# A change to a kernel

A Trainium2 kernel in raw Bass. Each change is traced through the code before it is run; then its result is given, and at the end why.

## The inputs

From the reference program:

~~~python
D_MODEL = 1024
BATCH = 1
SEQ = 256
DEPTH = 2
D_MIX = D_MODEL
POOL_WIDTH = D_MIX // 4
POOL_WINDOWS = (2, 4, 8, 16)
POOL_GROUP = POOL_WIDTH // len(POOL_WINDOWS)
QK_NOPE = 128
QK_ROPE = 64
V_HEAD = 128
ATTN_WIDTH = D_MIX - POOL_WIDTH
N_HEADS = ATTN_WIDTH // V_HEAD
Q_LORA = 384
KV_LORA = 256
IN_WIDTH = POOL_WIDTH + Q_LORA + KV_LORA + QK_ROPE
ROPE_THETA = 10000.0
Q_BLOCK = 128
N_EXPERTS = 64
TOP_K = 8
N_GROUPS = 8
TOPK_GROUPS = 4
D_EXPERT = D_MODEL // 4
ROUTED_SCALE = 2.5
DISPATCH_BLOCK = 256
DEEPNORM_ALPHA = (2.0 * DEPTH) ** 0.25
DEEPNORM_BETA = (8.0 * DEPTH) ** -0.25
LN_EPS = 1e-5
RMS_EPS = 1e-6
kernel_name = "hybrid_pool_mla_moe_deepnorm_adaln"
_drawn_inputs = setup_inputs
def setup_inputs(seed: int = 0) -> dict:
    key = jax.random.key(seed)
    ks = jax.random.split(key, 26)
    L, D, E, F = DEPTH, D_MODEL, N_EXPERTS, D_EXPERT
    def nrm(k, shape, scale):
        return jax.random.normal(k, shape, jnp.float32) * scale
    return {
        "x": nrm(ks[0], (BATCH, SEQ, D), 1.0),
        "c": nrm(ks[1], (BATCH, D), 1.0),
        "positions": (jnp.arange(SEQ, dtype=jnp.int32)[None, :]
                      + jax.random.randint(ks[2], (BATCH, 1), 0, 4096, dtype=jnp.int32)),
        "w_ada": nrm(ks[3], (L, D, 6 * D), D ** -0.5),
        "b_ada": nrm(ks[4], (L, 6 * D), 0.01),
        "w_in": nrm(ks[5], (L, D, IN_WIDTH), D ** -0.5),
        "q_norm_g": 1.0 + nrm(ks[6], (L, Q_LORA), 0.01),
        "kv_norm_g": 1.0 + nrm(ks[7], (L, KV_LORA), 0.01),
        "w_uq": nrm(ks[8], (L, Q_LORA, N_HEADS * (QK_NOPE + QK_ROPE)), Q_LORA ** -0.5),
        "w_ukv": nrm(ks[9], (L, KV_LORA, N_HEADS * (QK_NOPE + V_HEAD)), KV_LORA ** -0.5),
        "w_pool": nrm(ks[10], (L, len(POOL_WINDOWS), POOL_GROUP, POOL_GROUP), POOL_GROUP ** -0.5),
        "pool_scale": 1.0 + nrm(ks[11], (L, POOL_WIDTH), 0.1),
        "w_out": nrm(ks[12], (L, D_MIX, D), DEEPNORM_BETA * D_MIX ** -0.5),
        "ln1_g": 1.0 + nrm(ks[13], (L, D), 0.01),
        "ln1_b": nrm(ks[14], (L, D), 0.01),
        "w_router": nrm(ks[15], (L, D, E), D ** -0.5),
        "router_bias": nrm(ks[16], (L, E), 0.01),
        "w_exp_gate": nrm(ks[17], (L, E, D, F), D ** -0.5),
        "w_exp_up": nrm(ks[18], (L, E, D, F), D ** -0.5),
        "w_exp_down": nrm(ks[19], (L, E, F, D), DEEPNORM_BETA * F ** -0.5),
        "w_sh_gate": nrm(ks[20], (L, D, F), D ** -0.5),
        "w_sh_up": nrm(ks[21], (L, D, F), D ** -0.5),
        "w_sh_down": nrm(ks[22], (L, F, D), DEEPNORM_BETA * F ** -0.5),
        "ln2_g": 1.0 + nrm(ks[23], (L, D), 0.01),
        "ln2_b": nrm(ks[24], (L, D), 0.01),
    }
def setup_inputs(seed=0):
    import zlib
    import numpy as np
    out = dict(_drawn_inputs(seed))
    spreads = {}
    factors = {'q_norm_g': 7.072, 'kv_norm_g': 4.11}
    for name, (base, spread) in spreads.items():
        noise = np.random.default_rng([zlib.crc32(name.encode()), seed]).standard_normal(out[name].shape)
        drawn = base * np.exp(spread * noise) if base else spread * noise
        out[name] = __import__('jax').numpy.asarray(drawn.astype(out[name].dtype))
    for name, factor in factors.items():
        out[name] = (out[name] * factor).astype(out[name].dtype)
    return out
~~~

## The kernel

This version passes the check below. Parts that the changes do not touch are left out, as marked.

~~~python
from contextlib import ExitStack
import numpy as np
import concourse.bass as bass
from concourse import mybir
P = 128
F32 = mybir.dt.float32
F32R = mybir.dt.float32r
I32 = mybir.dt.int32
ALU = mybir.AluOpType
ACT = mybir.ActivationFunctionType
AX_X = mybir.AxisListType.X
NT = 2
T = NT * P
D = 1024
KT = D // P
L = 2
assert L == 2
WINDOWS = (2, 4, 8, 16)
POOL = 256
QL, KVL, ROPE, NOPE, VH = 384, 256, 64, 128, 128
HALF = ROPE // 2
H = 6
INW = POOL + QL + KVL + ROPE
HW = INW // 2
QW = NOPE + ROPE
E, NG, TOPG, TOPK = 64, 8, 4, 8
F = 256
FT = F // P
PAIR_UNIT = P // 2
QUAD_UNIT = P // 4
CYCLE = 8
CYCLES = E // CYCLE
ROUNDS = 3
RING = 4
ALPHA = (2.0 * L) ** 0.25
LN_EPS, RMS_EPS = 1e-5, 1e-6
ROUTED = 2.5
SCALE = float(QW) ** -0.5
NEG = -1e30
ADA_W = 2048
ADA_PARTS = 6 * D // ADA_W
ADA_BUFS = 4
ADA_USES = ADA_PARTS * KT // ADA_BUFS
TWO_PI_PARTS = (6.28125, 0.0019350051879882812, 3.0199159819567396e-07)
MAGIC = 12582912.0
SLOT_W = 3 * KT * F
DVE_LINKS = 92
B0 = 1
MAXB = B0 + L * CYCLES * (2 * (T // PAIR_UNIT) + T // QUAD_UNIT)
C_ID = 0
C_GATE = C_ID + P
C_MASK = C_GATE + NT * 4
C_UP = C_MASK + 3 * P
C_ONE = C_UP + P
C_IOTA = C_ONE + P
C_FREQ = C_IOTA + PAIR_UNIT
C_LT = C_FREQ + HALF
C_KEY = C_LT + NG * NG
C_KEYC = C_KEY + E
C_NUM = C_KEYC + 1
C_ORDER = C_NUM + 1
C_WEIGHT = C_ORDER + E
C_STEP = C_WEIGHT + E
C_N = C_STEP + T // QUAD_UNIT
def shape_constants():
# ... lines 66 to 82 left out
    c[:, C_WEIGHT:C_WEIGHT + E] = np.tile([1.0] * 4 + [2.0] * 4, CYCLES)[None, :]
# ... lines 84 to 102 left out
def decoder_trunk(nc, x, c, positions, w_ada, b_ada, w_in, q_norm_g, kv_norm_g, w_uq, w_ukv, w_pool,
                  pool_scale, w_out, ln1_g, ln1_b, w_router, router_bias, w_exp_gate, w_exp_up,
                  w_exp_down, w_sh_gate, w_sh_up, w_sh_down, ln2_g, ln2_b, consts_dram, band_dram, out):
    mod_dram = nc.dram_tensor("mod_rows", (L, 6 * D), F32, kind="Internal").ap()
    ds = bass.ds
    with ExitStack() as ctx:
        ctx.enter_context(nc.allow_non_contiguous_dma(reason="short vectors laid on partitions"))
        def sb(name, cols, dt=F32, rows=P):
            return ctx.enter_context(nc.sbuf_tensor(name, [rows, cols], dt))
        def sem(name):
            return ctx.enter_context(nc.semaphore(name))
        ring = sb("ring", RING * SLOT_W)
        w1 = sb("w1", KT * D)
        w2 = sb("w2", 4560)
        scat = ctx.enter_context(nc.sbuf_tensor("scat", [P, T + 2 * D], F32R))
        router_sb = sb("router_sb", KT * E)
        x_sb = sb("x_sb", NT * D)
        xT = sb("xT", KT * T)
# ... lines 121 to 133 left out
        win3 = w1[:, 0:KT * INW].rearrange("p (k n) -> p k n", k=KT)
# ... lines 135 to 138 left out
        ident = const[:, C_ID:C_ID + P]
# ... lines 140 to 143 left out
        def gate_w(s):
            return ring[:, s * SLOT_W:s * SLOT_W + KT * F].rearrange("p (k f) -> p k f", k=KT)
        def up_w(s):
            return ring[:, s * SLOT_W + KT * F:s * SLOT_W + 2 * KT * F].rearrange("p (k f) -> p k f", k=KT)
        def down_w(s):
            return ring[:, s * SLOT_W + 2 * KT * F:(s + 1) * SLOT_W].rearrange("p (k d) -> p k d", k=FT)
        def gate_up(s):
            return ring[:, s * SLOT_W:s * SLOT_W + 2 * KT * F].rearrange("p (q k f) -> p q k f", q=2, k=KT)
# ... lines 152 to 156 left out
        def carve(n):
            at[0] += n
            return ring[:, at[0] - n:at[0]]
# ... lines 160 to 178 left out
        PT = temp[:, 768:1536].rearrange("p (b n) -> p b n", b=2)
        junk = temp[:, 1536:1536 + QL]
        mt = [0]
        def moe(n):
            mt[0] += n
            return w2[:, mt[0] - n:mt[0]]
        h2p = moe(NT * D).rearrange("p (j d) -> p j d", j=NT)
        hTb = moe(KT * P).rearrange("p (k n) -> p k n", k=KT)
        ST = scat[:, 0:T]
        y_hi, y_lo = scat[:, T:T + D], scat[:, T + D:]
        S = moe(NT * P).rearrange("p (j n) -> p j n", j=NT)
        sil = moe(F)
        mid = moe(F)
        midT = moe(FT * P).rearrange("p (k n) -> p k n", k=FT)
        R = moe(NT * E).rearrange("p (j e) -> p j e", j=NT)
        G = moe(NT * E).rearrange("p (j e) -> p j e", j=NT)
        Rc = moe(NT * 4).rearrange("p (j g) -> p j g", j=NT)
        Gc = const[:, C_GATE:C_GATE + NT * 4].rearrange("p (j g) -> p j g", j=NT)
        TW = P + NT * 4
        ident_gates = const[:, C_ID:C_ID + TW]
        gslot = moe(1)
        sel = moe(NT * E).rearrange("p (j e) -> p j e", j=NT)
        shmid = hTb[:, 0:4, :].rearrange("p k n -> p (k n)").rearrange("p (k t) -> p k t", k=FT)
        rbias = moe(E)
        assert mt[0] <= 4560
        shsil = temp[:, 1536:2048]
        def rt(i, n=NT * E):
            return temp[:, i:i + n]
# ... lines 207 to 248 left out
        ps = ctx.enter_context(nc.psum_tensor("ps", [P, 8, 512], F32))
        acc3 = ps[:, 0:4, :].rearrange("p (j h) n -> p j h n", j=NT)
        MOD_BANK = (7, 4, 7)
        B_F, B_T, B_0, B_1 = 4, 5, 6, 7
# ... lines 253 to 255 left out
        lat_ready krp_ready band_in tm_done tm_ready lat_done latT_ready krT_done krT_ready vec_in wpool_in pool_done
        pool_ready w2_in jobs_done jobsA_ready jobsD_ready qr_ready qrT_done qrT_ready scores_done s_ready
        exp_ready probs_ready pT_done PT_ready pv_done pv_ready wout_in mix_done rows1_in rows2_in ln_stats
        ln_std folded fold_link x1_ready x2_ready h2_ready h2T_done h2T_ready router_in rbias_in logits_done esc_ready sh_up_done
        shsil_ready shmid_ready sel_ready sh_gate_done rank_done table_ready rg_ready
        sh_landed gu_half_done S_ready gath_done hT_ready gu_done sil_ready mid_ready midT_done midT_ready down_done
        ST_done ST_ready y0_ready y1_ready scat_done sh_free out_done ang_ready hi_ready y_free count_ready key_ready place_ready order_done gc_ready rc_ready pro_link
        dve_link waits_passed dist_ready""".split()
        s = {n: sem(n) for n in names}
        ada_landed = [sem(f"ada_landed{i}") for i in range(ADA_BUFS)]
        ada_used = [sem(f"ada_used{i}") for i in range(ADA_BUFS)]
        gu_landed = [[sem(f"gu_landed{half}_{i}") for i in range(RING // 2)] for half in range(2)]
        down_landed = [sem(f"down_landed{i}") for i in range(RING // 2)]
        def passed(eng):
            eng.sem_inc(s["waits_passed"], 1)
        def btab_value(eng, r):
            return eng.value_load(btab[0:1, ds(r, 1)], min_val=B0, max_val=MAXB)
        def blocks(eng, r):
            begin = btab_value(eng, r)
            return begin, btab_value(eng, r + 1)
        def placed(eng, place):
            return eng.value_load(otab[0:1, ds(place, 1)], min_val=0, max_val=E - 1)
        block = ctx.enter_context(nc.Block())
        def start_counts(eng, counts="", twice="", ones=()):
            for n in counts.split():
                eng.sem_inc(s[n], B0)
            for n in twice.split():
                eng.sem_inc(s[n], 2 * B0)
            for one in ones:
                eng.sem_inc(one, 1)
        @block.sync
        def _(sp):
# ... lines 288 to 291 left out
            def ada_tiles(l, first, end):
                for t in range(first, end):
                    part, kt = divmod(t, KT)
                    sp.wait_ge(ada_used[t % ADA_BUFS], l * ADA_USES + t // ADA_BUFS + 1)
                    src = w_ada[ds(l, 1), kt * P:(kt + 1) * P, part * ADA_W:(part + 1) * ADA_W]
                    sp.dma_start(ada[t % ADA_BUFS], src.rearrange("a p (g n) -> p (a g) n", g=4)).then_inc(ada_landed[t % ADA_BUFS], 16)
            def ada_bias(l, part):
                src = b_ada[ds(l, 1), part * ADA_W:(part + 1) * ADA_W]
                for g in range(4):
                    sp.dma_start(mod_bias[part][32 * g:32 * g + 32, :],
                                 src[:, g * 512:(g + 1) * 512].to_broadcast([32, 512])).then_inc(s["bias_in"], 16)
            def store_mod(l, part):
                sp.wait_ge(s["mod_val_ready"], l * 3 + part + 1)
                dst = mod_dram[ds(l, 1), part * ADA_W:(part + 1) * ADA_W].rearrange("a (g n) -> (a g) n", g=4)
                sp.dma_start(dst, mod_val[part][0:P:32, :]).then_inc(s["mod_written"], 16)
                sp.wait_ge(s["mod_written"], (l * 2 + part) * 16)
            def lay(w, l):
                return w[ds(l, 1)]
            def load_gate_up(l, half, slots, experts):
                kts = slice(half * KT // 2, (half + 1) * KT // 2)
                for slot, e in zip(slots, experts):
                    for dst, w in ((gate_w, w_exp_gate), (up_w, w_exp_up)):
                        src = w[ds(l, 1), ds(e, 1)].rearrange("a b (p k) f -> p (a b k) f", k=KT)
                        sp.dma_start(dst(slot)[:, kts, :], src[:, kts, :]).then_inc(gu_landed[half][slot // 2], 16)
            def load_down(l, slots, experts):
                for slot, e in zip(slots, experts):
                    sp.dma_start(down_w(slot), w_exp_down[ds(l, 1), ds(e, 1)].rearrange("a b (k p) d -> p (a b k) d", p=P)).then_inc(down_landed[slot // 2], 16)
            def row(dst, src, sm_):
                sp.dma_start(dst, src.to_broadcast([P, D])).then_inc(sm_, 16)
            def load_w_in(l):
                sp.dma_start(win3, lay(w_in, l).rearrange("a (k p) n -> p (a k) n", p=P)).then_inc(s["win_in"], 16)
            load_w_in(0)
            sp.wait_ge(s["table_ready"], 1)
            with sp.Fori(0, L) as l:
                def mod_row(dst, m, sm_):
                    row(dst, mod_dram[ds(l, 1), m * D:(m + 1) * D], sm_)
                sp.wait_ge(s["sh_free"], l + 1)
                ada_bias(l, 0)
                used = btab_value(sp, CYCLES * ROUNDS)
                sp.wait_ge(s["gu_done"], used)
                passed(sp)
                ada_tiles(l, 0, 2)
                sp.wait_ge(s["down_done"], used * 2)
                passed(sp)
                ada_tiles(l, 2, 4)
                ada_tiles(l, 4, 8)
                sp.wait_ge(s["layer_ready"], l + 1)
                ada_bias(l, 1)
                ada_bias(l, 2)
                sp.dma_start(colv[:, 0:3], lay(q_norm_g, l).rearrange("a (k p) -> p (a k)", p=P)).then_inc(s["vec_in"], 16)
                sp.dma_start(colv[:, 3:5], lay(kv_norm_g, l).rearrange("a (k p) -> p (a k)", p=P)).then_inc(s["vec_in"], 16)
                sp.dma_start(colv[:, 5:7], lay(pool_scale, l).rearrange("a (k p) -> p (a k)", p=P)).then_inc(s["vec_in"], 16)
                ada_tiles(l, 8, 16)
                sp.dma_start(band_sb, band_dram).then_inc(s["band_in"], 16)
# ... lines 346 to 366 left out
                sp.wait_ge(s["pv_ready"], (l + 1) * H)
                sp.dma_start(gate_w(3), lay(w_sh_gate, l).rearrange("a (p k) f -> p (a k) f", k=KT)).then_inc(s["sh_landed"], 16)
                sp.dma_start(up_w(3), lay(w_sh_up, l).rearrange("a (p k) f -> p (a k) f", k=KT)).then_inc(s["sh_landed"], 16)
                sp.dma_start(down_w(3), lay(w_sh_down, l).rearrange("a (k p) d -> p (a k) d", p=P)).then_inc(s["sh_landed"], 16)
                for half in range(2):
                    load_gate_up(l, half, (2,), (2,))
                load_down(l, (2,), (2,))
                sp.wait_ge(s["mix_done"], (l + 1) * NT * 2)
                passed(sp)
                with sp.If(l < L - 1):
                    load_w_in(L - 1)
                sp.wait_ge(s["x1_ready"], l + 1)
                mod_row(g_row, 5, s["rows2_in"])
                row(lng_row, lay(ln2_g, l), s["rows2_in"])
                row(lnb_row, lay(ln2_b, l), s["rows2_in"])
                sp.wait_ge(s["sh_up_done"], l + 1)
                passed(sp)
                for half in range(2):
# ... lines 385 to 410 left out
            for j in range(NT):
                sp.wait_ge(s["x2_ready"], (L - 1) * NT + j + 1)
                sp.dma_start(out[0, j * P:(j + 1) * P, :], x3[:, j, :]).then_inc(s["out_done"], 16)
            sp.wait_ge(s["out_done"], NT * 16)
        @block.tensor
        def _(pe):
            mm = nc.tensor.matmul
            tr = nc.tensor.transpose
            start_counts(pe, "gu_half_done gu_done midT_done ST_done scat_done", "gath_done down_done",
                         [s["sh_free"], *ada_used])
            pe.wait_ge(s["consts_in"], 16)
            pe.wait_ge(s["c_in"], 16)
            tr(ps[:, 4, 0:KT], c8, ident[0:KT, 0:KT]).then_inc(s["cT_done"], 1)
            pe.wait_ge(s["c32_ready"], 1)
            def modulation(l, part, kts=range(KT)):
                for kt in kts:
                    t = part * KT + kt
                    pe.wait_ge(ada_landed[t % ADA_BUFS], (l * ADA_USES + t // ADA_BUFS + 1) * 16)
                    passed(pe)
                    for g in range(4):
                        last = mm(ps[32 * g:32 * g + 32, MOD_BANK[part], :], c32v[:, kt, :], ada[t % ADA_BUFS][:, g, :],
                                  start=kt == 0, stop=kt == KT - 1)
                    last.then_inc(ada_used[t % ADA_BUFS], 1)
            with pe.Fori(0, L) as l:
# ... lines 435 to 440 left out
                for kt in range(KT):
# ... lines 442 to 446 left out
                    if kt % 2:
                        last.then_inc(s["xT_done"], 1)
                pe.wait_ge(s["win_in"], (l + 1) * 16)
                for kt in range(KT):
                    pe.wait_ge(s["xT_ready"], l * KT + kt + 1)
                    for j in range(NT):
                        for half in range(2):
                            last = mm(ps[:, 2 * j + half, 0:HW], xT3[:, kt, j * P:(j + 1) * P],
                                      win3[:, kt, half * HW:(half + 1) * HW], start=kt == 0, stop=kt == KT - 1)
# ... lines 456 to 493 left out
                def job_bank(n):
                    if n in (6, 7):
                        pe.wait_ge(s["jobsD_ready"], l * 2 + n - 5)
                    elif n >= 8:
                        pe.wait_ge(s["jobsA_ready"], l * 10 + n - 7)
                    return ps[:, 2 + n % 6, :]
# ... lines 500 to 549 left out
                def turn_probs(h):
                    pe.wait_ge(s["probs_ready"], l * H + h + 1)
                    for i in range(3):
                        last = tr(ps[:, h, i * P:(i + 1) * P], sP[:, h % 2, i * P:(i + 1) * P], ident)
                    last.then_inc(s["pT_done"], 1)
# ... lines 555 to 592 left out
                def shared(w, bank, f):
                    for kt in range(KT):
                        last = mm(ps[:, bank, f * T:(f + 1) * T], w[:, kt, f * P:(f + 1) * P], xT3[:, kt, :],
                                  start=kt == 0, stop=kt == KT - 1)
                    return last
# ... lines 598 to 618 left out
                            last = mm(acc3[:, j, half, :], shmid[:, f, j * P:(j + 1) * P],
                                      down_w(3)[:, f, half * 512:(half + 1) * 512], start=f == 0, stop=f == FT - 1)
                last.then_inc(s["sh_free"], 1)
                def gather(b, half, quarters=(0, 1)):
                    for kt in range(4 * half + 2 * quarters[0], 4 * half + 2 * quarters[-1] + 2):
                        for j in range(NT):
                            last = mm(ps[:, B_0 + half, (kt % 4) * P:(kt % 4 + 1) * P], h2p[:, j, kt * P:(kt + 1) * P],
                                      S[:, j, :], start=j == 0, stop=j == NT - 1)
                    if quarters[-1] == 1:
                        last.then_inc(s["gath_done"], 1)
                def turned(b):
                    for j in range(NT):
                        last = mm(ps[:, B_T, j * TW:(j + 1) * TW], S[:, j, :],
                                  ident_gates, start=True, stop=True)
                    last.then_inc(s["ST_done"], 1)
                pe.wait_ge(s["table_ready"], l + 2)
                pe.wait_ge(s["shmid_ready"], l + 1)
                passed(pe)
                b0 = pe.value_load(btab[0:1, 0:1], min_val=B0, max_val=MAXB)
                pe.wait_ge(s["S_ready"], b0 + l + 1)
                gather(b0, 0)
                turned(b0)
                gather(b0, 1)
                with pe.Fori(0, CYCLES) as i:
                    end = btab_value(pe, i * ROUNDS)
                    for rd, slots in enumerate(((0, 1), (2, 3), (0, 1, 2, 3))):
# ... lines 645 to 651 left out
                        with pe.Fori(begin, end) as b:
# ... lines 653 to 655 left out
                            for kt in range(KT):
# ... lines 657 to 661 left out
                                for g, k in enumerate(slots):
                                    last = mm(ps[unit * g:unit * g + unit, B_F, :].rearrange("p (q f) -> p q f", q=2),
                                              hTb[:, kt, unit * g:unit * g + unit], gate_up(k)[:, :, kt, :],
                                              start=kt == 0, stop=kt == KT - 1)
                            last.then_inc(s["gu_done"], 1)
                            pe.wait_ge(s["S_ready"], b + l + 2)
                            gather(b + 1, 0, (0,))
                            pe.wait_ge(s["mid_ready"], b + 1)
                            pe.wait_ge(s["ST_ready"], b + l + 1)
                            for f in range(FT):
                                last = tr(ps[:, B_T, f * P:(f + 1) * P], mid[:, f * P:(f + 1) * P], ident)
                            last.then_inc(s["midT_done"], 1)
                            gather(b + 1, 0, (1,))
                            def down(half, bank):
                                for f in range(FT):
                                    for g, k in enumerate(slots):
                                        last = mm(ps[unit * g:unit * g + unit, bank, :], midT[:, f, unit * g:unit * g + unit],
                                                  down_w(k)[:, f, half * 512:(half + 1) * 512], start=f == 0, stop=f == FT - 1)
                                last.then_inc(s["down_done"], 1)
                            for q in halves:
                                pe.wait_ge(down_landed[q], loads * 32)
                            passed(pe)
                            pe.wait_ge(s["midT_ready"], b + 1)
                            down(0, B_1)
                            turned(b + 1)
                            down(1, B_F)
                            pe.wait_ge(s["y0_ready"], b + 1)
                            gather(b + 1, 1)
                            for half in range(2):
                                if half == 1:
                                    pe.wait_ge(s["y1_ready"], b + 1)
                                for j in range(NT):
                                    for part in (y_hi, y_lo):
                                        last = mm(acc3[:, j, half, :], ST[:, j * P:(j + 1) * P],
                                                  part[:, half * 512:(half + 1) * 512], start=False, stop=True,
                                                  skip_group_check=True)
                            last.then_inc(s["scat_done"], 1)
                last = btab_value(pe, CYCLES * ROUNDS)
                pe.wait_ge(s["hT_ready"], (last + l + 1) * 2)
        @block.scalar
        def _(act):
            fn = nc.scalar.activation
            start_counts(act, "sil_ready", "hT_ready")
            act.wait_ge(s["cT_done"], 1)
            fn(c32v, ps[:, 4, 0:KT].unsqueeze(2).to_broadcast([P, KT, 32]), ACT.Silu).then_inc(s["c32_ready"], 1)
            act.wait_ge(s["ang_ready"], 1)
            fn(sinv, ang, ACT.Sin)
            fn(cosv, red, ACT.Sin).then_inc(s["rope_ready"], 1)
            with act.Fori(0, L) as l:
                act.wait_ge(s["modl_ready"], l + 1)
# ... lines 712 to 747 left out
                def exps(h):
                    act.wait_ge(s["s_ready"], l * H + h + 1)
                    fn(sP[:, h % 2, 0:P], sP[:, h % 2, 0:P], ACT.Exp, scale=SCALE, bias=nmx[:, h, 0:1], accum_out=sm[:, h, 0:1])
                    fn(sP[:, h % 2, P:3 * P], sP[:, h % 2, P:3 * P], ACT.Exp, scale=SCALE, bias=nmx[:, h, 1:2],
                       accum_out=sm[:, h, 1:2]).then_inc(s["exp_ready"], 1)
                def mixed(h):
                    act.wait_ge(s["pv_done"], l * H + h + 1)
                    fn(xT3[:, 2 + h, :], ps[:, h, 0:T], ACT.Copy).then_inc(s["pv_ready"], 1)
# ... lines 756 to 766 left out
                def norm(which):
                    for j in range(NT):
                        count = (2 * l + which) * NT + j + 1
                        act.wait_ge(s["ln_stats"], count)
                        fn(std[:, j:j + 1], mv[:, j, 1:2], ACT.Sqrt, bias=eps_ln).then_inc(s["ln_std"], 1)
                norm(0)
                for b in range(4):
                    act.wait_ge(s["h2T_done"], l * 4 + b + 1)
                    fn(xT3[:, 2 * b:2 * b + 2, :], ps[:, 4 + b, :].rearrange("p (k t) -> p k t", k=2), ACT.Copy).then_inc(s["h2T_ready"], 1)
                act.wait_ge(s["x1_ready"], l + 1)
                act.wait_ge(s["logits_done"], l + 1)
                fn(score.rearrange("p j e -> p (j e)"), ps[:, 4, 0:NT * E], ACT.Exp, scale=-1.0).then_inc(s["esc_ready"], 1)
                act.wait_ge(s["sh_gate_done"], l + 1)
                fn(shsil, ps[:, 5, :], ACT.Silu).then_inc(s["shsil_ready"], 1)
                def gathered(b, half):
                    act.wait_ge(s["gath_done"], (b + l) * 2 + half + 1)
                    fn(hTb[:, 4 * half:4 * half + 4, :], ps[:, B_0 + half, :].rearrange("p (k n) -> p k n", k=4), ACT.Copy).then_inc(s["hT_ready"], 1)
                act.wait_ge(s["table_ready"], l + 2)
                passed(act)
                b0 = act.value_load(btab[0:1, 0:1], min_val=B0, max_val=MAXB)
                gathered(b0, 0)
                gathered(b0, 1)
                with act.Fori(0, CYCLES * ROUNDS) as r:
                    begin, end = blocks(act, r)
                    with act.Fori(begin, end) as b:
                        act.wait_ge(s["gu_done"], b + 1)
                        act.wait_ge(s["mid_ready"], b)
                        fn(sil, ps[:, B_F, 0:F], ACT.Silu).then_inc(s["sil_ready"], 1)
                        gathered(b + 1, 0)
                        gathered(b + 1, 1)
                norm(1)
        @block.gpsimd
        def _(pool):
            eng = nc.gpsimd
            start_counts(pool, "S_ready rc_ready dist_ready")
            eng.memset(eps_ln, LN_EPS)
            eng.memset(eps_rms, RMS_EPS).then_inc(s["eps_set"], 1)
            pool.wait_ge(s["consts_in"], 16)
            with pool.Fori(0, L) as l:
                def one_hot(count, n):
                    shape = [P, NT, n, P // n]
                    iota = const[:, C_IOTA:C_IOTA + P // n].unsqueeze(1).unsqueeze(1).to_broadcast(shape)
                    eng.tensor_tensor(S.rearrange("p j (g n) -> p j g n", g=n), iota,
                                      Rc[:, :, 0:n].unsqueeze(3).to_broadcast(shape), ALU.subtract).then_inc(s["dist_ready"], 1)
                    pool.wait_ge(s["dist_ready"], count)
                    passed(pool)
                    return eng.tensor_scalar(S, S, 0.0, None, ALU.is_equal)
                product = hTb.rearrange("p k n -> p (k n)")
                pool.wait_ge(s["rows1_in"], (l + 1) * 80)
                pool.wait_ge(s["jobs_done"], (l + 1) * 12)
                passed(pool)
                eng.tensor_tensor(product, lnb_row, sc_row, ALU.mult).then_inc(s["fold_link"], 1)
                pool.wait_ge(s["fold_link"], l + 1)
                passed(pool)
                eng.tensor_tensor(sh_row, sh_row, product, ALU.add)
                eng.tensor_tensor(sc_row, sc_row, lng_row, ALU.mult).then_inc(s["folded"], 1)
                pool.wait_ge(s["table_ready"], l + 2)
                passed(pool)
                with pool.Fori(0, CYCLES) as i:
                    end = btab_value(pool, i * ROUNDS)
                    for rd in range(ROUNDS):
                        begin, end = end, btab_value(pool, i * ROUNDS + rd + 1)
                        copies = l * (CYCLES * ROUNDS) + i * ROUNDS + rd
                        experts = [placed(pool, i * CYCLE + 2 * rd + g) for g in range(2 if rd < 2 else 4)]
                        pool.wait_ge(s["ST_done"], begin + l)
                        pool.wait_ge(s["rc_ready"], copies + begin)
                        passed(pool)
                        width = 4 // len(experts)
                        for g, e in enumerate(experts):
                            cols = slice(g * width, (g + 1) * width)
                            eng.tensor_copy(Gc[:, :, cols], G[:, :, ds(e, 1)].to_broadcast([P, NT, width]))
                            last = eng.tensor_copy(Rc[:, :, g:g + 1], R[:, :, ds(e, 1)])
                        last.then_inc(s["rc_ready"], 1)
                        with pool.Fori(begin, end) as b:
                            pool.wait_ge(s["rc_ready"], copies + 1 + b)
                            pool.wait_ge(s["gath_done"], (b + l) * 2)
                            one_hot(b + l + 1, len(experts)).then_inc(s["S_ready"], 1)
                            eng.tensor_scalar(Rc[:, :, 0:len(experts)], Rc[:, :, 0:len(experts)], -float(width * QUAD_UNIT), None, ALU.add).then_inc(s["rc_ready"], 1)
                last = btab_value(pool, CYCLES * ROUNDS)
                pool.wait_ge(s["rc_ready"], (l + 1) * (CYCLES * ROUNDS) + last)
                pool.wait_ge(s["gath_done"], (last + l) * 2)
                one_hot(last + l + 1, 4).then_inc(s["S_ready"], 1)
        @block.vector
        def _(dve):
# ... lines 851 to 853 left out
            def plink(ins):
                links[0] += 1
                ins.then_inc(s["pro_link"], 1)
                dve.wait_ge(s["pro_link"], links[0])
# ... lines 858 to 865 left out
            def reduce_angle(dst, quarter):
                plink(v.tensor_scalar(turns, ang, 0.15915494309189535, 0.25 * quarter, ALU.mult, ALU.add))
                plink(v.tensor_scalar(turns, turns, MAGIC, None, ALU.add))
                plink(v.tensor_scalar(turns, turns, -MAGIC, None, ALU.add))
                src = ang
                for part in TWO_PI_PARTS:
                    plink(v.scalar_tensor_tensor(dst, turns, -part, src, ALU.mult, ALU.add))
                    src = dst
                if quarter:
                    plink(v.tensor_scalar(dst, dst, 1.5707963267948966, None, ALU.add))
                return v.tensor_scalar(dst, dst, 3.1415925, -3.1415925, ALU.min, ALU.max)
# ... lines 877 to 882 left out
            with dve.Fori(0, L) as l:
                def link(ins, own=False):
                    links[1] += 1
                    ins.then_inc(s["dve_link"], 1)
                    dve.wait_ge(s["dve_link"], l * DVE_LINKS + links[1])
                    if own:
                        passed(dve)
                def mod_value(part, plus_one):
                    if part == 1:
                        dve.wait_ge(s["mod1_summed"], l + 1)
                    else:
                        dve.wait_ge(ada_used[(part * KT + KT - 1) % ADA_BUFS], l * ADA_USES + (part * KT + KT - 1) // ADA_BUFS + 2)
                    dve.wait_ge(s["bias_in"], (l * 3 + part + 1) * 64)
                    first = v.tensor_tensor(mod_val[part], ps[:, MOD_BANK[part], :], mod_bias[part], ALU.add)
                    if plus_one is None:
                        return first
                    link(first)
                    return v.tensor_scalar(mod_val[part][plus_one, :], mod_val[part][plus_one, :], 1.0, None, ALU.add)
# ... lines 901 to 959 left out
                def scores(h):
                    dve.wait_ge(s["scores_done"], l * H + h + 1)
                    if h >= 2:
                        dve.wait_ge(s["pT_done"], l * H + h - 1)
                    link(v.tensor_tensor(sP[:, h % 2, :], ps[:, h, 0:3 * P], mask, ALU.add))
                    v.reduce_max(mx[:, h, 0:1], sP[:, h % 2, 0:P], AX_X)
                    link(v.reduce_max(mx[:, h, 1:2], sP[:, h % 2, P:3 * P], AX_X))
                    v.tensor_scalar(nmx[:, h, :], mx[:, h, :], -SCALE, None, ALU.mult).then_inc(s["s_ready"], 1)
# ... lines 968 to 975 left out
                def norm_stats(which, j):
                    for half in range(2):
                        q = slice(half * 512, (half + 1) * 512)
                        if which == 0:
                            dve.wait_ge(s["mix_done"], (l * NT + j) * 2 + half + 1)
                        link(v.tensor_tensor(t3[:, j, q], acc3[:, j, half, :], g_row[:, q], ALU.mult))
                        link(v.scalar_tensor_tensor(t3[:, j, q], x3[:, j, q], ALPHA, t3[:, j, q], ALU.mult, ALU.add))
                        ins = v.bn_stats(bn[:, j, 6 * half:6 * half + 6], t3[:, j, q])
                    link(ins, own=True)
                    v.bn_aggr(mv[:, j, :], bn[:, j, :]).then_inc(s["ln_stats"], 1)
                def normalise(which, j):
                    dve.wait_ge(s["ln_std"], (2 * l + which) * NT + j + 1)
                    link(v.reciprocal(rstd[:, j:j + 1], std[:, j:j + 1]))
                    link(v.tensor_scalar(t3[:, j, :], t3[:, j, :], mv[:, j, 0:1], rstd[:, j:j + 1], ALU.subtract, ALU.mult))
                def norm_x(j):
                    link(v.tensor_tensor(x3[:, j, :], t3[:, j, :], lng_row, ALU.mult))
                    return v.tensor_tensor(x3[:, j, :], x3[:, j, :], lnb_row, ALU.add)
# ... lines 993 to 1003 left out
                        v.tensor_tensor(hv, hv, offset[:, :, ks], ALU.add).then_inc(s["h2_ready"], 1)
# ... lines 1005 to 1080 left out
                def turned(b):
                    dve.wait_ge(s["ST_done"], b + l + 1)
                    passed(dve)
                    for g in range(4):
                        q = slice(g * QUAD_UNIT, (g + 1) * QUAD_UNIT)
                        v.tensor_scalar(gslot[q, :], ps[q, B_T, P + g:P + g + 1],
                                        ps[q, B_T, TW + P + 4 + g:TW + P + 5 + g], None, ALU.add)
                    return v.tensor_copy(ST.rearrange("p (j n) -> p j n", j=NT),
                                         ps[:, B_T, 0:NT * TW].rearrange("p (j n) -> p j n", j=NT)[:, :, 0:P])
                def parts(b, half, bank):
                    hi, lo = (y[:, half * 512:(half + 1) * 512] for y in (y_hi, y_lo))
                    dve.wait_ge(s["down_done"], b * 2 + half + 1)
                    v.tensor_copy(hi, ps[:, bank, :]).then_inc(s["hi_ready"], 1)
                    dve.wait_ge(s["hi_ready"], b * 2 + half + 1)
                    return v.tensor_tensor(lo, ps[:, bank, :], hi.bitcast(F32), ALU.subtract)
                turned(b0).then_inc(s["ST_ready"], 1)
                with dve.Fori(0, CYCLES * ROUNDS) as r:
                    begin, end = blocks(dve, r)
                    with dve.Fori(begin, end) as b:
# ... lines 1100 to 1103 left out
                        v.scalar_tensor_tensor(mid, ps[:, B_F, F:2 * F], gslot, sil, ALU.mult, ALU.mult).then_inc(s["mid_ready"], 1)
                        dve.wait_ge(s["midT_done"], b + 1)
                        dve.wait_ge(s["down_done"], b * 2)
                        v.tensor_copy(midT.rearrange("p k n -> p (k n)"), ps[:, B_T, 0:FT * P]).then_inc(s["midT_ready"], 1)
                        parts(b, 0, B_1).then_inc(s["y0_ready"], 1)
                        parts(b, 1, B_F).then_inc(s["y1_ready"], 1)
                        dve.wait_ge(s["scat_done"], b + 1)
                        turned(b + 1).then_inc(s["ST_ready"], 1)
                total = btab_value(dve, CYCLES * ROUNDS)
                dve.wait_ge(s["scat_done"], total)
                dve.wait_ge(s["hT_ready"], (total + l + 1) * 2)
                dve.wait_ge(s["rows2_in"], (l + 1) * 48)
                for j in range(NT):
# ... lines 1117 to 1122 left out
_INS = ["x", "c", "positions", "w_ada", "b_ada", "w_in", "q_norm_g", "kv_norm_g", "w_uq", "w_ukv", "w_pool",
        "pool_scale", "w_out", "ln1_g", "ln1_b", "w_router", "router_bias", "w_exp_gate", "w_exp_up",
        "w_exp_down", "w_sh_gate", "w_sh_up", "w_sh_down", "ln2_g", "ln2_b"]
def kernel(**inputs):
# ... lines 1127 to 1131 left out
    for name in _INS + ["consts", "band"]:
        a = np.ascontiguousarray({"consts": consts, "band": band}[name] if name in ("consts", "band") else inputs[name])
        arrays[f"in_{name}"] = a
        args.append(nc.dram_tensor(f"in_{name}", a.shape, mybir.dt.from_np(a.dtype), kind="ExternalInput").ap())
    out = nc.dram_tensor("out_x", (1, T, D), F32, kind="ExternalOutput").ap()
# ... lines 1137 to 1140 left out
~~~

## The check

Each version is built for the chip and then run in the instruction-level simulator with its race detector on. The run must end, and the outputs must be finite and agree with the reference within bounds. A version can fail by a data race, a semaphore race, a deadlock, NaN or inf, wrong values, a read of memory that it has not written, or a refusal by the build. The simulator fills memory that was never written with NaN and refuses most reads of bytes that still belong to an earlier tile. The race detector takes semaphore waits and drains, with what follows from them, as order. Queue order serves between TensorE's matmuls and transposes, except in the row-tile case below; on another engine it does not order a compute instruction's write after an earlier compute instruction's read, whatever the distance. It also counts as data races, when nothing orders them, two engines on one PSUM bank and 32-partition quadrant, reads included; two matmuls from different row tiles of one tiling mode into one bank and quadrant; and two Pool instructions in which different Q7 cores both read or both write the same 16 partitions, the cores being counted from each operand's start partition. A wait on an engine's compute instruction covers its earlier compute instructions. Most reads of SBUF or PSUM bytes last written under another tensor's name are refused, padding included.

## Change 1, to the kernel above

~~~diff
--- before.py
+++ after.py
@@ -112,9 +112,11 @@
         def sem(name):
             return ctx.enter_context(nc.semaphore(name))
         ring = sb("ring", RING * SLOT_W)
+        w1_at = -(-nc.sbuf_base // 32) * 32
         w1 = sb("w1", KT * D)
-        w2 = sb("w2", 4560)
-        scat = ctx.enter_context(nc.sbuf_tensor("scat", [P, T + 2 * D], F32R))
+        hx = nc.alloc_sbuf_tensor_at("hx", [P, 2 * NT * D], F32R, offset=w1_at)
+        w2 = sb("w2", 4304)
+        scat = ctx.enter_context(nc.sbuf_tensor("scat", [P, T + 2 * D + NT * P], F32R))
         router_sb = sb("router_sb", KT * E)
         x_sb = sb("x_sb", NT * D)
         xT = sb("xT", KT * T)
@@ -185,8 +187,10 @@
         h2p = moe(NT * D).rearrange("p (j d) -> p j d", j=NT)
         hTb = moe(KT * P).rearrange("p (k n) -> p k n", k=KT)
         ST = scat[:, 0:T]
-        y_hi, y_lo = scat[:, T:T + D], scat[:, T + D:]
-        S = moe(NT * P).rearrange("p (j n) -> p j n", j=NT)
+        y_hi, y_lo = scat[:, T:T + D], scat[:, T + D:T + 2 * D]
+        S = scat[:, T + 2 * D:].rearrange("p (j n) -> p j n", j=NT)
+        hx_hi, hx_lo = (hx[:, i * NT * D:(i + 1) * NT * D].rearrange("p (j d) -> p j d", j=NT) for i in range(2))
+        G_sb = w1[:, 2 * NT * D:2 * NT * D + D]
         sil = moe(F)
         mid = moe(F)
         midT = moe(FT * P).rearrange("p (k n) -> p k n", k=FT)
@@ -200,7 +204,7 @@
         sel = moe(NT * E).rearrange("p (j e) -> p j e", j=NT)
         shmid = hTb[:, 0:4, :].rearrange("p k n -> p (k n)").rearrange("p (k t) -> p k t", k=FT)
         rbias = moe(E)
-        assert mt[0] <= 4560
+        assert mt[0] <= 4304
         shsil = temp[:, 1536:2048]
         def rt(i, n=NT * E):
             return temp[:, i:i + n]
@@ -260,7 +264,7 @@
         shsil_ready shmid_ready sel_ready sh_gate_done rank_done table_ready rg_ready
         sh_landed gu_half_done S_ready gath_done hT_ready gu_done sil_ready mid_ready midT_done midT_ready down_done
         ST_done ST_ready y0_ready y1_ready scat_done sh_free out_done ang_ready hi_ready y_free count_ready key_ready place_ready order_done gc_ready rc_ready pro_link
-        dve_link waits_passed dist_ready""".split()
+        hi_copied hx_ready G_ready gT_done dve_link waits_passed dist_ready""".split()
         s = {n: sem(n) for n in names}
         ada_landed = [sem(f"ada_landed{i}") for i in range(ADA_BUFS)]
         ada_used = [sem(f"ada_used{i}") for i in range(ADA_BUFS)]
@@ -320,7 +324,6 @@
                 sp.dma_start(dst, src.to_broadcast([P, D])).then_inc(sm_, 16)
             def load_w_in(l):
                 sp.dma_start(win3, lay(w_in, l).rearrange("a (k p) n -> p (a k) n", p=P)).then_inc(s["win_in"], 16)
-            load_w_in(0)
             sp.wait_ge(s["table_ready"], 1)
             with sp.Fori(0, L) as l:
                 def mod_row(dst, m, sm_):
@@ -334,6 +337,9 @@
                 sp.wait_ge(s["down_done"], used * 2)
                 passed(sp)
                 ada_tiles(l, 2, 4)
+                sp.wait_ge(s["gT_done"], (used + l) * 2)
+                passed(sp)
+                load_w_in(l)
                 ada_tiles(l, 4, 8)
                 sp.wait_ge(s["layer_ready"], l + 1)
                 ada_bias(l, 1)
@@ -371,10 +377,6 @@
                 for half in range(2):
                     load_gate_up(l, half, (2,), (2,))
                 load_down(l, (2,), (2,))
-                sp.wait_ge(s["mix_done"], (l + 1) * NT * 2)
-                passed(sp)
-                with sp.If(l < L - 1):
-                    load_w_in(L - 1)
                 sp.wait_ge(s["x1_ready"], l + 1)
                 mod_row(g_row, 5, s["rows2_in"])
                 row(lng_row, lay(ln2_g, l), s["rows2_in"])
@@ -416,7 +418,7 @@
         def _(pe):
             mm = nc.tensor.matmul
             tr = nc.tensor.transpose
-            start_counts(pe, "gu_half_done gu_done midT_done ST_done scat_done", "gath_done down_done",
+            start_counts(pe, "gu_half_done gu_done midT_done ST_done scat_done", "gath_done gT_done down_done",
                          [s["sh_free"], *ada_used])
             pe.wait_ge(s["consts_in"], 16)
             pe.wait_ge(s["c_in"], 16)
@@ -619,16 +621,23 @@
                             last = mm(acc3[:, j, half, :], shmid[:, f, j * P:(j + 1) * P],
                                       down_w(3)[:, f, half * 512:(half + 1) * 512], start=f == 0, stop=f == FT - 1)
                 last.then_inc(s["sh_free"], 1)
-                def gather(b, half, quarters=(0, 1)):
-                    for kt in range(4 * half + 2 * quarters[0], 4 * half + 2 * quarters[-1] + 2):
-                        for j in range(NT):
-                            last = mm(ps[:, B_0 + half, (kt % 4) * P:(kt % 4 + 1) * P], h2p[:, j, kt * P:(kt + 1) * P],
-                                      S[:, j, :], start=j == 0, stop=j == NT - 1)
-                    if quarters[-1] == 1:
-                        last.then_inc(s["gath_done"], 1)
+                def gather(half):
+                    q = slice(half * 512, (half + 1) * 512)
+                    for j in range(NT):
+                        for part in (hx_hi, hx_lo):
+                            last = mm(ps[:, B_0 + half, :], S[:, j, :], part[:, j, q],
+                                      start=j == 0 and part is hx_hi, stop=j == NT - 1 and part is hx_lo)
+                    last.then_inc(s["gath_done"], 1)
+                def turn_gathered(b, half):
+                    pe.wait_ge(s["G_ready"], (b + l) * 2 + half + 1)
+                    passed(pe)
+                    for k in range(4):
+                        c = 4 * half + k
+                        last = tr(ps[:, B_1 - half, k * P:(k + 1) * P], G_sb[:, c * P:(c + 1) * P], ident)
+                    last.then_inc(s["gT_done"], 1)
                 def turned(b):
                     for j in range(NT):
-                        last = mm(ps[:, B_T, j * TW:(j + 1) * TW], S[:, j, :],
+                        last = mm(ps[:, B_T, j * TW:(j + 1) * TW], S[:, j, :].bitcast(F32),
                                   ident_gates, start=True, stop=True)
                     last.then_inc(s["ST_done"], 1)
                 pe.wait_ge(s["table_ready"], l + 2)
@@ -636,9 +645,13 @@
                 passed(pe)
                 b0 = pe.value_load(btab[0:1, 0:1], min_val=B0, max_val=MAXB)
                 pe.wait_ge(s["S_ready"], b0 + l + 1)
-                gather(b0, 0)
+                pe.wait_ge(s["hx_ready"], (l + 1) * NT)
+                gather(0)
                 turned(b0)
-                gather(b0, 1)
+                gather(1)
+                pe.wait_ge(s["G_ready"], (b0 + l + 1) * 2)
+                turn_gathered(b0, 0)
+                turn_gathered(b0, 1)
                 with pe.Fori(0, CYCLES) as i:
                     end = btab_value(pe, i * ROUNDS)
                     for rd, slots in enumerate(((0, 1), (2, 3), (0, 1, 2, 3))):
@@ -665,13 +678,13 @@
                                               start=kt == 0, stop=kt == KT - 1)
                             last.then_inc(s["gu_done"], 1)
                             pe.wait_ge(s["S_ready"], b + l + 2)
-                            gather(b + 1, 0, (0,))
+                            gather(0)
                             pe.wait_ge(s["mid_ready"], b + 1)
                             pe.wait_ge(s["ST_ready"], b + l + 1)
                             for f in range(FT):
                                 last = tr(ps[:, B_T, f * P:(f + 1) * P], mid[:, f * P:(f + 1) * P], ident)
                             last.then_inc(s["midT_done"], 1)
-                            gather(b + 1, 0, (1,))
+                            gather(1)
                             def down(half, bank):
                                 for f in range(FT):
                                     for g, k in enumerate(slots):
@@ -682,11 +695,14 @@
                                 pe.wait_ge(down_landed[q], loads * 32)
                             passed(pe)
                             pe.wait_ge(s["midT_ready"], b + 1)
-                            down(0, B_1)
+                            pe.wait_ge(s["G_ready"], (b + l) * 2 + 3)
+                            down(0, B_0)
                             turned(b + 1)
                             down(1, B_F)
+                            pe.wait_ge(s["G_ready"], (b + l) * 2 + 4)
+                            turn_gathered(b + 1, 0)
                             pe.wait_ge(s["y0_ready"], b + 1)
-                            gather(b + 1, 1)
+                            turn_gathered(b + 1, 1)
                             for half in range(2):
                                 if half == 1:
                                     pe.wait_ge(s["y1_ready"], b + 1)
@@ -701,7 +717,7 @@
         @block.scalar
         def _(act):
             fn = nc.scalar.activation
-            start_counts(act, "sil_ready", "hT_ready")
+            start_counts(act, "sil_ready", "hT_ready G_ready")
             act.wait_ge(s["cT_done"], 1)
             fn(c32v, ps[:, 4, 0:KT].unsqueeze(2).to_broadcast([P, KT, 32]), ACT.Silu).then_inc(s["c32_ready"], 1)
             act.wait_ge(s["ang_ready"], 1)
@@ -776,24 +792,37 @@
                 act.wait_ge(s["x1_ready"], l + 1)
                 act.wait_ge(s["logits_done"], l + 1)
                 fn(score.rearrange("p j e -> p (j e)"), ps[:, 4, 0:NT * E], ACT.Exp, scale=-1.0).then_inc(s["esc_ready"], 1)
+                act.wait_ge(s["mix_done"], (l + 1) * NT * 2)
+                act.wait_ge(s["h2_ready"], (l + 1) * NT * 2)
+                for j in range(NT):
+                    fn(hx_hi[:, j, :], h2p[:, j, :], ACT.Copy).then_inc(s["hi_copied"], 1)
                 act.wait_ge(s["sh_gate_done"], l + 1)
                 fn(shsil, ps[:, 5, :], ACT.Silu).then_inc(s["shsil_ready"], 1)
                 def gathered(b, half):
                     act.wait_ge(s["gath_done"], (b + l) * 2 + half + 1)
-                    fn(hTb[:, 4 * half:4 * half + 4, :], ps[:, B_0 + half, :].rearrange("p (k n) -> p k n", k=4), ACT.Copy).then_inc(s["hT_ready"], 1)
+                    passed(act)
+                    fn(G_sb[:, half * 512:(half + 1) * 512], ps[:, B_0 + half, :], ACT.Copy).then_inc(s["G_ready"], 1)
+                def gathered_T(b, half):
+                    act.wait_ge(s["gT_done"], (b + l) * 2 + half + 1)
+                    passed(act)
+                    fn(hTb[:, 4 * half:4 * half + 4, :], ps[:, B_1 - half, :].rearrange("p (k n) -> p k n", k=4), ACT.Copy).then_inc(s["hT_ready"], 1)
                 act.wait_ge(s["table_ready"], l + 2)
                 passed(act)
                 b0 = act.value_load(btab[0:1, 0:1], min_val=B0, max_val=MAXB)
-                gathered(b0, 0)
-                gathered(b0, 1)
+                for half in range(2):
+                    gathered(b0, half)
+                for half in range(2):
+                    gathered_T(b0, half)
                 with act.Fori(0, CYCLES * ROUNDS) as r:
                     begin, end = blocks(act, r)
                     with act.Fori(begin, end) as b:
                         act.wait_ge(s["gu_done"], b + 1)
                         act.wait_ge(s["mid_ready"], b)
                         fn(sil, ps[:, B_F, 0:F], ACT.Silu).then_inc(s["sil_ready"], 1)
-                        gathered(b + 1, 0)
-                        gathered(b + 1, 1)
+                        for half in range(2):
+                            gathered(b + 1, half)
+                        for half in range(2):
+                            gathered_T(b + 1, half)
                 norm(1)
         @block.gpsimd
         def _(pool):
@@ -820,6 +849,10 @@
                 passed(pool)
                 eng.tensor_tensor(sh_row, sh_row, product, ALU.add)
                 eng.tensor_tensor(sc_row, sc_row, lng_row, ALU.mult).then_inc(s["folded"], 1)
+                for j in range(NT):
+                    pool.wait_ge(s["hi_copied"], l * NT + j + 1)
+                    passed(pool)
+                    eng.tensor_tensor(hx_lo[:, j, :], h2p[:, j, :], hx_hi[:, j, :].bitcast(F32), ALU.subtract).then_inc(s["hx_ready"], 1)
                 pool.wait_ge(s["table_ready"], l + 2)
                 passed(pool)
                 with pool.Fori(0, CYCLES) as i:
@@ -839,12 +872,12 @@
                         last.then_inc(s["rc_ready"], 1)
                         with pool.Fori(begin, end) as b:
                             pool.wait_ge(s["rc_ready"], copies + 1 + b)
-                            pool.wait_ge(s["gath_done"], (b + l) * 2)
+                            pool.wait_ge(s["ST_done"], b + l)
                             one_hot(b + l + 1, len(experts)).then_inc(s["S_ready"], 1)
                             eng.tensor_scalar(Rc[:, :, 0:len(experts)], Rc[:, :, 0:len(experts)], -float(width * QUAD_UNIT), None, ALU.add).then_inc(s["rc_ready"], 1)
                 last = btab_value(pool, CYCLES * ROUNDS)
                 pool.wait_ge(s["rc_ready"], (l + 1) * (CYCLES * ROUNDS) + last)
-                pool.wait_ge(s["gath_done"], (last + l) * 2)
+                pool.wait_ge(s["ST_done"], last + l)
                 one_hot(last + l + 1, 4).then_inc(s["S_ready"], 1)
         @block.vector
         def _(dve):
@@ -1105,7 +1138,7 @@
                         dve.wait_ge(s["midT_done"], b + 1)
                         dve.wait_ge(s["down_done"], b * 2)
                         v.tensor_copy(midT.rearrange("p k n -> p (k n)"), ps[:, B_T, 0:FT * P]).then_inc(s["midT_ready"], 1)
-                        parts(b, 0, B_1).then_inc(s["y0_ready"], 1)
+                        parts(b, 0, B_0).then_inc(s["y0_ready"], 1)
                         parts(b, 1, B_F).then_inc(s["y1_ready"], 1)
                         dve.wait_ge(s["scat_done"], b + 1)
                         turned(b + 1).then_inc(s["ST_ready"], 1)
~~~

### Trace

1. The hunks in order.
- `hx` (F32R, 4096 columns) is placed at `w1_at`, over the start of `w1`; `w2` shrinks to 4304; `scat` grows by 256 columns.
- `S` moves into `scat` (F32R); `hx_hi`, `hx_lo` view `hx`; `G_sb` is `w1[:, 4096:5120]`.
- The assert follows 4304. New semaphores: `hi_copied hx_ready G_ready gT_done`.
- `load_w_in` moves into the layer loop behind `gT_done`; the `mix_done` wait and the `If` go.
- PE: `gT_done` starts at 2; `gather` becomes an F32R matmul over a whole bank; `turn_gathered` transposes `G_sb` into bank `B_1 - half`; `down(0)` moves to `B_0`.
- ACT: `G_ready` starts at 2; copy to `hx_hi`; `gathered`, `gathered_T`.
- Pool: writes `hx_lo`; `one_hot` now waits on `ST_done`.
- DVE: `parts(b, 0, B_0)`.

Partly left out: kernel, refill, shape_constants, and kernel lines 645 to 661 and 1100 to 1103.

2. Space in `w2`. Old sum: 2048+1024+256+256+256+256+128+128+8+1+128+64 = 4553. Without `S` it is 4297, within 4304. `w2` loses 1 KiB and `scat` gains 1 KiB, so the net growth is zero.

3. Names over `w1`. `hx` covers columns 0..4095 and `G_sb` begins at 4096, so they are disjoint. `hx_hi` is written by ACT and `hx_lo` by Pool under the name `hx` before `hx_ready` reaches `(l+1)*2`. `win3` spans 8×960 = 7680 columns and is rewritten whole by `load_w_in(l)` each layer. The load of `w_out` (lines 346 to 366) is not printed. ACT's `mix_done` wait precedes the first `hx` write.

4. `load_w_in(l)` against the last gathers. At l=0, `used`=1 and the wait is `gT_done >= 2`, met by the start count. Each layer adds two per block plus two for the prologue, so after layer 0 the count is 2 + 2(used−1) + 2 = 2(used+1). That equals `(used + l) * 2` at l=1, the last increment, which covers all earlier PE reads of `hx` and `G_sb`. The order holds.

5. Operands. `S` is now F32R and Pool writes it, first as a difference and then through `is_equal`; Pool also writes `hx_lo` as F32R, and ACT writes `hx_hi` as F32R. All are SBUF operands. Whether these engines may output F32R, the Trainium skill does not say; the printed kernel has only DVE doing so. This remains an open risk of refusal. The F32R matmuls write 128 partitions × 512 columns, one bank, with `start` on the first of four only.

6. Counts for `G_ready`, l=0, b0=1. Start 2; the prologue gives 3 and 4. PE waits `(1+0+1)*2` = 4, met. In block b=1, `gathered(2,0)` waits `gath_done >= 5`, given by `gather(0)`, and raises `G_ready` to 5; PE waits `2+3` = 5, then 6. `turn_gathered(2, 0)` waits 5, already passed. `gT_done` runs 5, 6 against `gathered_T` waits 5, 6. At l=1 the prologue extra is absorbed by `+ l`. No cycle appears.

7. `S` rewritten by Pool. Readers of S(b+1) in block b are `gather(0)`, `gather(1)` and then `turned(b + 1)`, which comes last. `ST_done` is 1 at start, 2 after the prologue, b+2 after block b (l=0). `one_hot` for block b waits `ST_done >= b`. For b=3 that is `turned` in block 1, which read S(2) after both gathers. Closed for the loop.

8. Is the same true for the prologue? Its order is `gather(0)`, `turned(b0)`, `gather(1)`: here `turned` is not the last reader. S(1) is built in Pool trip b=1. Trip b=2 waits `ST_done >= 2`, which `turned(b0)` gives, and then writes `S` with `eng.tensor_tensor(S.rearrange(...), iota, ...)`. The PE's `gather(1)` comes after `turned(b0)` and reads `S[:, j, :]`. The removed wait `gath_done >= (2+0)*2` = 4 was exactly the increment of that second gather.

9. Does another Pool wait cover it? Trip b=2 has `rc_ready`, which Pool increments itself, and `dist_ready`, likewise its own. If b=2 opens a new round, the round head waits `ST_done >= begin + l` = 2, the same increment. `table_ready` and `hi_copied` come from before the prologue. Nothing links `gather(1)` to the Pool write. The write of S(2) and the read of S(1) by `gather(1)` are unordered in every layer. This is a write after read with no order.

10. Bank 6 (`B_0`) in the loop. `gather(0)` in block b=1 writes bank 6. The previous reader is `gathered_T(b0, 1)`, which reads bank `B_1 - 1` = 6. The gate/up matmuls need all of `hTb`, so a `hT_ready` wait should stand in the unprinted lines 653 to 661; it cannot be confirmed. In later blocks the DVE reads of `parts(b-1, 0, B_0)` are covered by `y0_ready >= b` passed in block b−1. `down(0, B_0)` follows `G_ready >= 5`, after ACT's read. `turn_gathered(b+1, 1)` writes bank 6 after `y0_ready >= b + 1`. These printed pairs are ordered.

11. Bank 7 (`B_1`). `gather(1)` writes it after `gathered_T(b, 0)` read it, subject to the same unprinted wait. `turn_gathered(b+1, 0)` follows `G_ready >= 6`. In the prologue both turns follow `G_ready >= 4`.

12. `G_sb` and `hTb`. `gathered(b+1, half)` rewrites `G_sb` after `gath_done`, an increment later on PE than the transposes of block b−1. `gathered_T(b+1, …)` rewrites `hTb` after `gT_done`, later than `gu_done` of block b. For `shmid`, which lies in `hTb`, the shared down matmuls precede the prologue's `gT_done`. All three close on printed waits.

13. `h2p` is read by ACT after `h2_ready >= (l+1)*4`, and by Pool after `hi_copied`, which inherits that order. Whether that count is the layer's last increment depends on lines 993 to 1003. Pool's `hx_lo` write in layer 1 follows `hi_copied`, which ACT raises after its `gT_done` waits of layer 0.

14. Weighing. The possible refusal of F32R outputs on Pool or ACT would come first but rests on no stated rule. The unordered pair of steps 8 and 9 rests on printed lines and arises at the first prologue of layer 0, whatever the routing: Pool overwrites `S` after `ST_done >= 2` while `gather(1)` still has to read it. The forecast is a data race on `S`.

Verdict before the run: it fails with a data race (chance of passing: 5 in 100).

### Result

The version failed with a data race.

~~~text
RaceCondition: Single-core race (core 0)
WRITE(scat) without proper synchronization with prior op READ(scat) which is PE instruction #378, but this WRITE is only synchronized with PE instructions through #376.
Prior Instruction I-1548 :  PE Matmult out=[dt.float32@ps_set+3584:[[4096, 128], [1, 512]]] in=[dt.float32r@hx_49_set+2560:[[4096, 128], [1, 512]], dt.float32r@scat_set+2304:[[2560, 128], [1, 128]]] start_tensor_calc=False stop_tensor_calc=False tile_size=(128, 128) tile_position=(0, 0) 
Current Instruction I-2599 :  PL TensorTensor wait:S[ST_done]>=R[Pool_tmp_2596] out=[dt.float32r@scat_set+2304:[[2560, 128], [1, 256]]] in=[dt.float32@const_set+776:[[1138, 128], [0, 2], [0, 2], [1, 64]], dt.float32@w2_set+4096:[[4304, 128], [4, 2], [1, 2], [0, 64]]] op=AluOpType.subtract  update:S[dist_ready]++1
~~~

## Trying a fix

Steps 8 and 9 found this: PE #378 is the prologue `gather(1)`'s second matmul, `hx_lo` at j=0, reading `S` at `scat` 2304; #376 ends `turned(b0)`, all that Pool's `ST_done` wait covers. The turn must become the prologue's last `S` reader, as in the loop.

~~~diff
--- before.py
+++ after.py
@@ -648,6 +648,6 @@
                 pe.wait_ge(s["hx_ready"], (l + 1) * NT)
                 gather(0)
+                gather(1)
                 turned(b0)
-                gather(1)
                 pe.wait_ge(s["G_ready"], (b0 + l + 1) * 2)
                 turn_gathered(b0, 0)
~~~

With `turned(b0)` last, its `ST_done` increment covers both prologue gathers, so Pool's wait for 2 orders the rewrite of `S`; layer 1 has the same form. No count or space total changes, and `turned(b0)` waits for nothing that `gather(1)` feeds. The remaining risk is a second fault in the new bank 6 and 7 traffic, the unprinted `hT_ready` waits or layer 1's reuse of `w1`; the printed pairs appear ordered. Chance of passing: 80 in 100.

The patched version passed the check.

The run confirms that moving `turned(b0)` behind `gather(1)` closes the race and that no second fault shows in the simulator; the patched version was not run on a chip. The patch cures the fault. It gives up the placing of the prologue's turn between the two gathers, once per layer, and keeps the rest of the change. The loop already turns last, so no other printed place needs mending. The turn did not have to come last: keeping Pool's `gath_done` wait beside the `ST_done` wait would also have ordered the prologue's gathers before the rewrite (not run).

## Why change 1 failed

A Pool write over a matmul's operand must be ordered, directly or through other waits, after the reading matmul or after a later PE compute instruction. The check counts a wait on an engine's compute instruction as covering its earlier compute instructions, and the Trainium skill, "TensorE: Matmul & The Clock Gate", states that matmuls start and finish in program order. Before the change, the `gath_done` wait stood on the second gather of each pair.

A chip is exposed too (not run). The Trainium skill, "Trainium Architecture — The Big Picture", says engines synchronize only through semaphores, so the gather could read distances or the next block's selection.

The trace in hindsight. Steps 8 and 9 decided it, and they hold.

Step 5's doubt is settled for the build: the failing version, with its F32R outputs on Pool and ACT, was built and reached the simulator.

Steps 10 and 11 rested on an unprinted `hT_ready` wait, step 13 on the unprinted lines that decide how often the printed `h2_ready` increment runs, step 3 on the unprinted `w_out` load, and step 4 on `used`=1 from a table whose setup is unprinted. The patched version left all of these as they were and passed, so none of them led to a fault that the check reports; the unprinted lines themselves remain unseen.

To carry over. When a wait that guards the overwrite of a buffer moves to another semaphore, check at every call site, in the prologue as well as the loop body, that the new semaphore's increment sits on the last reader or on a later compute instruction of the same engine, or that another wait covers that reader.
